# A change to a kernel

A Trainium2 kernel in raw Bass. Each change is traced through the code before it is run; then its result is given, and at the end why.

## The inputs

From the reference program:

~~~python
D_MODEL = 1024
BATCH = 1
SEQ = 256
DEPTH = 2
DEC_BATCH = 8
DEC_SEQ = 8
PAST_LEN = 1024
PAGE_SIZE = 128
N_A_LAYERS = DEPTH // 2
SSM_GROUP = 16
N_GROUPS = D_MODEL // SSM_GROUP
SSM_STATE = 64
DT_MIN = 1e-3
DT_MAX = 1e-1
N_HEADS = 16
HEAD_DIM = D_MODEL // N_HEADS
N_KV_HEADS = 4
GQA_GROUP = N_HEADS // N_KV_HEADS
CMP_BLOCK = 32
CMP_STRIDE = 16
CMP_HIDDEN = 2 * HEAD_DIM
SEL_BLOCK = 64
N_SEL = 16
WINDOW = 512
WIN_QBLOCK = 128
SEL_QBLOCK = 32
ROPE_THETA = 10000.0
D_FF = 2816
CONV_WIDTH = 3
EPS = 1e-6
NEG = -1e30
kernel_name = 'yoco_s5_nsa_convffn_step'
~~~

The reference program's inputs, by name, type and shape:

~~~text
x_prompt: float32 [1, 256, 1024]
x_sample: float32 [8, 8, 1024]
cache_nsa_paged: float32 [80, 128, 4, 4, 64]
cache_nsa_window: float32 [8, 512, 2, 4, 64]
state_ssm_re: float32 [1, 8, 64, 64]
state_ssm_im: float32 [1, 8, 64, 64]
state_ffn_conv: float32 [2, 8, 2, 5632]
page_table: int32 [8, 8]
c_prompt: float32 [1, 1024]
c_sample: float32 [8, 1024]
norm_pre: float32 [2, 2, 1024]
norm_post: float32 [2, 2, 1024]
w_mod: float32 [2, 2, 1024, 3072]
b_mod: float32 [2, 2, 3072]
ssm_lam_re: float32 [1, 64, 64]
ssm_lam_im: float32 [1, 64, 64]
ssm_log_dt: float32 [1, 64]
ssm_b_re: float32 [1, 64, 64, 16]
ssm_b_im: float32 [1, 64, 64, 16]
ssm_c_re: float32 [1, 64, 16, 64]
ssm_c_im: float32 [1, 64, 16, 64]
ssm_d: float32 [1, 1024]
w_glu: float32 [1, 1024, 1024]
b_glu: float32 [1, 1024]
ffn_w_up: float32 [2, 1024, 5632]
ffn_conv_w: float32 [2, 3, 5632]
ffn_conv_b: float32 [2, 5632]
ffn_w_down: float32 [2, 2816, 1024]
norm_kv: float32 [1024]
w_mod_kv: float32 [1024, 2048]
b_mod_kv: float32 [2048]
w_kv: float32 [1024, 1536]
cmp_pe: float32 [2, 32, 64]
cmp_w1: float32 [2, 2048, 128]
cmp_b1: float32 [2, 128]
cmp_w2: float32 [2, 128, 64]
w_qg: float32 [1, 1024, 1072]
w_o: float32 [1, 1024, 1024]
~~~

## The kernel

This version passes the check below. Parts that the changes do not touch are left out, as marked.

~~~python
from contextlib import ExitStack
import concourse.bass as bass
from concourse import mybir
P = 128
D, SEQ, DB, DS, PAST, PAGE = 1024, 256, 8, 8, 1024, 128
NH, KVH, GQA, HD = 16, 4, 4, 64
T = SEQ + DB * DS
NB = 1 + DB
KT = D // P
ST = 32
FT = 22
NPG = PAST // PAGE
WIN = 512
NC, NCP = 63, 15
# ... lines 15 to 20 left out
RING = 3
# ... lines 22 to 30 left out
VEC = [("norm_pre", 32), ("norm_post", 32), ("norm_kv", 8), ("b_mod", 112), ("ssm_d", 8), ("b_glu", 8),
# ... lines 32 to 37 stand in the diff
    AX = mybir.AxisListType.X
    ctx = ExitStack()
    with ctx:
        sems = {}
        def S(name):
            if name not in sems:
                sems[name] = ctx.enter_context(nc.semaphore(name))
            return sems[name]
        def sb(name, cols, dt=F32, rows=P):
# ... lines 47 to 58 stand in the diff
        vc = sb("vc", NB * 256)[:, :].rearrange("p (b n) -> p b n", b=NB)
        cmp_bias = sb("cmp_bias", 2)[:, :]
        eps = sb("eps", 1)[:, :]
# ... lines 62 to 68 stand in the diff
            return PS[:, i, :]
        def table(t, cols):
            out, at = {}, 0
# ... lines 72 to 75 left out
        C = table(consts, CONST)
        V = table(vec, VEC)
        ident = C["ident"]
# ... lines 79 to 83 left out
        def carver():
            at = [0]
            def carve(cols):
                v = arena[:, at[0]:at[0] + cols]
                at[0] += cols
                assert at[0] <= AR, at[0]
                return v
            return carve
        carve = carver()
# ... lines 93 to 96 left out
        HG = carve(2 * KVH * NC).rearrange("p (s h n) -> p s h n", s=2, h=KVH)
        E = carve(2 * ST * 32).rearrange("p (e s n) -> p e s n", e=2, s=ST)
# ... lines 99 to 108 stand in the diff
        decay4, t1, t2, z = unit(decay), unit(t1f), unit(t2f), unit(zf)
        VS = [unit(v) for v in VSf]
# ... lines 111 to 114 left out
        h0 = t2f[:, 0:512].rearrange("p (e s b) -> p e s b", e=2, s=ST)
# ... lines 116 to 145 stand in the diff
        rt1 = PT[:, 0:T]
# ... lines 147 to 163 left out
        stream, place = [], {}
        def add_chunk(name, loads, used_by, used_at):
            place[name] = len(stream)
            stream.append((name, loads, used_by, used_at))
        def whole(src):
            n = src.shape[-1]
            return [(lambda s, n=n: s[:, 0:n], src, None)]
        units = 2 * 8
        for j in range(6):
            add_chunk(f"mod{j}", whole(dram["w_mod"][j]), "mod_mm", j + 1)
        mod_of_unit = []
# ... lines 175 to 181 left out
        mod_bank = [5, 6, 5, 6, 5, 6] + [5] * 22
# ... lines 183 to 188 left out
        def ffn_chunks(l):
            for j in range(11):
                add_chunk(f"up{l}_{j}", whole(dram["w_up"][11 * l + j]), f"up{l}_mm", 2 * j + 2)
            for j in range(8):
                add_chunk(f"down{l}_{j}", whole(dram["w_down"][8 * l + j]), f"down{l}_mm", j + 1)
        ffn_chunks(0)
# ... lines 195 to 203 stand in the diff
            loads.append((lambda s: s[:, 2048:3072], dram["win_k"][b], None))
            add_chunk(f"k{b}", loads, "s_mm", NPJ + b + 1)
        def v_chunk(b):
            loads = [(lambda s, j=j: s[:, 256 * j:256 * j + 256], "pool_v", NPG * b + j) for j in range(NPG)]
# ... lines 208 to 217 left out
        landed = []
        slot_count = [0] * RING
        for n, (_, loads, _, _) in enumerate(stream):
            slot_count[n % RING] += 16 * len(loads)
            landed.append(slot_count[n % RING])
        def arrived(eng, name):
            n = place[name]
# ... lines 225 to 232 stand in the diff
        NV = [(5 if kind == "sample" else 3) for kind, _, _ in jobs]
        NPR = [(2 if kind == "sample" else 9) for kind, _, _ in jobs]
# ... lines 235 to 241 stand in the diff
        def _(sp):
            def page(i):
                return sp.value_load(pages[0:1, i:i + 1], min_val=0, max_val=dram["pool_v"].shape[0] - 1)
            def chunk(name):
                n = place[name]
                _, loads, _, _ = stream[n]
                if n >= RING:
                    _, _, used_by, used_at = stream[n - RING]
# ... lines 250 to 291 left out
                                 ).then_inc(S(f"xt{u % 2}_in"), 16)
# ... lines 293 to 298 stand in the diff
            for n in range(first_after, len(stream)):
                name = stream[n][0]
                chunk(name)
                if name == "kv0":
                    sp.wait_ge(S("conv_rows0"), 2 * FT)
# ... lines 304 to 310 stand in the diff
            sp.wait_ge(S("conv_rows1"), 2 * FT)
            sp.dma_start(dram["out_conv"][1], conv_rows.rearrange("p j a b r -> p (j a b r)")).then_inc(S("out_conv"), 16)
            sp.wait_ge(S("x_done3"), KT + 1)
            sp.dma_start(dram["out_y"], x).then_inc(S("out_y"), 16)
            sp.wait_ge(S("out_ssm"), 16)
            sp.wait_ge(S("out_conv"), 32)
            sp.wait_ge(S("out_kv"), 16)
# ... lines 318 to 331 stand in the diff
                    if k == 0:
# ... lines 333 to 336 left out
                mm.then_inc(S("sum"), 1)
# ... lines 338 to 368 stand in the diff
            for q in range(16):
# ... lines 370 to 386 left out
            def hidden(u):
                e = u // DB
                if u % DB == 0:
                    pe.wait_ge(S("w1_in"), 16 * (e + 1))
                    if e == 1:
                        pe.wait_ge(S("hid_ev"), u)
                    for l in range(16):
                        mm = pe.matmul(PS[:, 6, 500:501], w1[:, l, :], pe_[:, e, l:l + 1], start=(l == 0), stop=(l == 15))
                    mm.then_inc(S("pb_mm"), 1)
                    pe.wait_ge(S("pb_ev"), e + 1)
                pe.wait_ge(S(f"xt{u % 2}_in"), 16 * NPG * (u // 2 + 1))
                if u >= 1:
                    pe.wait_ge(S("hid_ev"), u)
                for l in range(16):
                    mm = pe.matmul(PS[:, 6, 0:KVH * NC], w1[:, l, :], XT[:, u % 2, :, l:l + 8 * (NC - 1) + 1:8],
                                   start=(l == 0), stop=(l == 15))
                mm.then_inc(S("hid_mm"), 1)
# ... lines 404 to 415 left out
            def outputs_of(u):
# ... lines 417 to 423 left out
                        mm = pe.matmul(PS[r:r + 32, 4, 0:T], CX[:, e, 2 * u + i, :], VS[u % 2][:, i, e, :], start=(e == 0), stop=(e == 1))
# ... lines 425 to 448 stand in the diff
                pe.matmul(PS[:, 4 + i % 2, 0:T], C["rot"], src, start=True, stop=True).then_inc(S("rope_mm"), 1)
            pe.wait_ge(S("kv_ev"), 12)
# ... lines 451 to 453 left out
            for e in range(2):
                for hd in range(KVH):
                    for par in range(2):
                        hp = hd % 2
# ... lines 458 to 466 left out
            pe.wait_ge(S("hp_ev"), 2)
# ... lines 468 to 470 left out
            mm.then_inc(S("pkc_mm"), 1)
# ... lines 472 to 507 stand in the diff
            pe.wait_ge(S("gate_ev"), 1)
# ... lines 509 to 549 left out
            def turned(j):
                kind, a, qt = jobs[j]
                sc = SC[j % 2]
                pe.wait_ge(S("p_ready"), before(NPR, j + 1))
                if kind == "prompt":
                    K = P * (qt + 1)
                    cols = [[(base + g * K + P * kt, P) for g in range(GQA)] for base in (0, 1024) for kt in range(qt + 1)]
                    cols.append([(2048 + NCP * g, NCP) for g in range(GQA)])
                    groups = [[(sc[:, c:c + n], n) for c, n in grp] for grp in cols]
# ... lines 559 to 570 stand in the diff
                    mm.then_inc(S("tr_mm"), 1)
            def values(j):
                kind, a, qt = jobs[j]
                if j >= 1:
                    pe.wait_ge(S("o_ev"), before(NOE, j))
                pe.wait_ge(S("tr_ev"), evacs_before[j + 1])
                if kind == "prompt":
                    hp = a % 2
                    out = PS[64 * hp:64 * hp + 64, 7, :]
                    ops = [(VT[:, kt, 256 * sl + HD * a:256 * sl + HD * a + HD], P) for sl in range(2) for kt in range(qt + 1)]
# ... lines 581 to 583 left out
                else:
                    vs = arrived(pe, f"v{a}")
# ... lines 586 to 592 stand in the diff
                                           start=(n == 0), stop=(n == len(ops) - 1))
                mm.then_inc(S("pv_mm"), 1)
            scores(0)
            for j in range(len(jobs)):
                if j + 1 < len(jobs):
# ... lines 598 to 605 stand in the diff
            sums(8)
        @block.scalar
        def _(act):
            def squares(r, src, ready, count):
                act.wait_ge(S(ready), count)
                act.activation(h[:, 0:4, :], src[:, 0:4, :], ACT.Square).then_inc(S("sqa"), 1)
            def root(r):
# ... lines 613 to 621 stand in the diff
                for m in range(4):
                    tile = mod_tile[j] + m
                    act.activation(mod[:, tile, :], PS[:, mod_bank[j], NB * m:NB * m + NB], ACT.Identity,
                                   bias=b_mod[:, tile:tile + 1]).then_inc(S("mod_ev"), 1)
            def tiles_out(tag, dst, n, ev, scale=1.0, banks=(0, 1, 2, 3)):
                for m in range(n):
                    act.wait_ge(S(f"{tag}_mm"), m + 1)
                    act.activation(dst[:, m, :], PS[:, banks[m % len(banks)], 0:T], ACT.Copy, scale=scale).then_inc(S(ev), 1)
            def ffn(l):
                act.wait_ge(S(f"ext_zero{l}"), 3)
                for j in range(FT):
# ... lines 633 to 639 left out
                    act.activation(e[:, :, 2:2 + SEQ], pair[:, :, 0:SEQ], ACT.Copy).then_inc(S(f"up_ev{l}"), 1)
                    act.activation(e[:, :, 2 + SEQ:].rearrange("p a (b r) -> p a b r", b=DB)[:, :, :, 2:],
                                   pair[:, :, SEQ:T].rearrange("p a (b r) -> p a b r", b=DB), ACT.Copy).then_inc(S(f"up_ev{l}"), 1)
# ... lines 643 to 663 stand in the diff
            act.activation(pr["mag"], pr["lrdt"], ACT.Exp).then_inc(S("mag"), 1)
            act.wait_ge(S("phases"), 2)
            act.activation(E[:, 1], phase_sin, ACT.Sin, scale=TWO_PI_IN).then_inc(S("trig"), 1)
            act.activation(E[:, 0], phase_cos, ACT.Sin, scale=TWO_PI_IN).then_inc(S("trig"), 1)
# ... lines 668 to 676 left out
            def hidden(u):
                e = u // DB
                if u % DB == 0:
                    act.wait_ge(S("pb_mm"), e + 1)
                    act.activation(cmp_bias[:, e:e + 1], PS[:, 6, 500:501], ACT.Identity, bias=V["cmp_b1"][:, e:e + 1]).then_inc(S("pb_ev"), 1)
                    act.wait_ge(S("pb_ev"), e + 1)
                act.wait_ge(S("hid_mm"), u + 1)
                if u >= 2:
                    act.wait_ge(S("kc_mm"), u - 1)
                act.activation(HG[:, u % 2].rearrange("p h n -> p (h n)"), PS[:, 6, 0:KVH * NC], ACT.Gelu_apprx_tanh,
                               bias=cmp_bias[:, e:e + 1]).then_inc(S("hid_ev"), 1)
# ... lines 688 to 694 left out
            def last_states(u):
                act.wait_ge(S("s_ready"), u + 1)
                v = VS[u % 2]
                act.activation(FS[:, 2 * u:2 * u + 2, :, 0], v[:, :, :, SEQ - 1], ACT.Copy).then_inc(S("last_states"), 1)
                act.activation(FS[:, 2 * u:2 * u + 2, :, 1:], v[:, :, :, SEQ + DS - 1::DS], ACT.Copy).then_inc(S("last_states"), 1)
            def gelu(f):
# ... lines 701 to 713 stand in the diff
            last_states(units - 1)
# ... lines 715 to 731 left out
            tiles_out("kv", KV, 12, "kv_ev")
            for e in range(2):
                act.wait_ge(S("pair_mm"), e + 1)
                act.activation(XP[:, KVH * e:KVH * e + KVH, :].rearrange("p h n -> p (h n)"), bank(e), ACT.Copy).then_inc(S("pair_ev"), 1)
            for e in range(2):
                act.wait_ge(S("pcmp_mm"), e + 1)
                act.activation(HP[:, e, :], PS[:, 2 + e, 0:KVH * NCP], ACT.Gelu_apprx_tanh, bias=cmp_bias[:, e:e + 1]).then_inc(S("hp_ev"), 1)
# ... lines 739 to 753 stand in the diff
                sc, s = SC[j % 2], j % 2
# ... lines 755 to 757 left out
                if kind == "prompt":
                    K = P * (qt + 1)
# ... lines 760 to 764 left out
                else:
                    for i, v in enumerate((sc[:, 0:1032], sc[:, 1032:1552])):
                        act.activation(v, v, ACT.Exp, bias=nmax[:, s, i:i + 1], accum_out=ssum[:, s, i:i + 1]).then_inc(S("exp"), 1)
                for n in range(NG[j]):
                    G = groups_before[j] + n
                    act.wait_ge(S("tr_mm"), G + 1)
# ... lines 771 to 777 stand in the diff
                        rows = NCP if kind == "prompt" and n == NG[j] - 1 else P
                        act.activation(PT[0:rows, 512 * n:512 * n + 512], PS[0:rows, bk, :], ACT.Copy).then_inc(S("tr_ev"), 1)
                act.wait_ge(S("pv_mm"), j + 1)
                if kind == "prompt":
                    hh, hp = a // 2, a % 2
# ... lines 783 to 801 left out
        def _(pool):
            pool.memset(eps, EPS).then_inc(S("eps"), 1)
            pool.memset(BX, 0.0).then_inc(S("zeroed"), 1)
# ... lines 805 to 810 stand in the diff
# ... lines 811 to 824 left out
                    pool.tensor_tensor(grid(pt1), fine(x1), coarse(x2), ALU.mult).then_inc(S("pool_chain"), 1)
                    pool.tensor_tensor(grid(pt2), fine(y1), coarse(y2), ALU.mult).then_inc(S("pool_chain"), 1)
# ... lines 827 to 877 left out
        def _(dve):
            chain, posted = [0], {}
            def link(ins):
                chain[0] += 1
                ins.then_inc(S("dve_chain"), 1)
                dve.wait_ge(S("dve_chain"), chain[0])
            def post(ins, name, own=True):
                posted[name] = posted.get(name, 0) + 1
                ins.then_inc(S(name), 1)
                if own:
                    dve.wait_ge(S(name), posted[name])
            def tt(out, a, b, op):
                return dve.tensor_tensor(out, a, b, op)
# ... lines 891 to 895 left out
            def samples(v):
                return v[:, :, SEQ:T].rearrange("p k (b t) -> p k b t", b=DB)
# ... lines 898 to 907 stand in the diff
# ... lines 908 to 915 left out
            def norm_weights(tile, pre, post_):
# ... lines 917 to 919 left out
                if post_ is not None:
                    g_ = mod[:, tile + 16:tile + 24, :]
                    link(tt(g_, g_, post_.unsqueeze(2).broadcast_to([P, KT, NB]), ALU.mult))
            def ts(out, a, s1, s2, op0, op1=None):
# ... lines 924 to 951 stand in the diff
            post(tt(pr["lrdt"], lr, pr["dt"], ALU.mult), "lrdt")
# ... lines 953 to 986 left out
            link(tt(pr["z_re"], pr["u"], pr["v"], ALU.add))
# ... lines 988 to 993 stand in the diff
# ... lines 994 to 1015 left out
            dve.wait_ge(S("x_in"), 16)
# ... lines 1017 to 1020 left out
# ... lines 1021 to 1026 stand in the diff
            def sine(s):
# ... lines 1028 to 1032 left out
            for u in range(units):
# ... lines 1034 to 1051 left out
                link(tt(v[:, :, 0, :], t1[:, :, 0, :], t2[:, :, 1, :], ALU.subtract))
# ... lines 1053 to 1072 stand in the diff
            inverse(3)
            added(3, 40, 1)
# ... lines 1075 to 1080 stand in the diff
                link(tt(dst, src, C["cos"], ALU.mult))
                post(tt(dst, dst, rt1, ALU.add), "roped")
            for i, m in enumerate((4, 5, 8, 9)):
# ... lines 1084 to 1089 stand in the diff
            dve.wait_ge(S("spread_mm"), 1)
# ... lines 1091 to 1119 left out
            for j, (kind, a, qt) in enumerate(jobs):
# ... lines 1121 to 1126 left out
                if kind == "prompt":
                    K = P * (qt + 1)
# ... lines 1129 to 1156 left out
                if kind == "prompt":
# ... lines 1158 to 1161 left out
                    for br in (1, 2):
                        for g in range(GQA):
                            i = 4 * br + g
                            post(ts(views[br][:, g, :], views[br][:, g, :], fac[:, s, i:i + 1], None, ALU.mult), "p_ready", own=False)
# ... lines 1166 to 1171 stand in the diff
            added(6, 64, 2)
# ... lines 1173 to 1178 stand in the diff
            inverse(8)
            added(8, 88, 3)
def _weight_chunks(w, group):
    K, M = w.shape
    kt, mt = K // P, M // P
# ... lines 1184 to 1193 left out
    half = HD // 2
# ... lines 1195 to 1284 left out
    up = pairs(i["ffn_w_up"])
# ... lines 1286 to 1296 left out
    conv = o["out_conv"].reshape(2, P, FT, 2, NB, 2).transpose(0, 4, 5, 3, 2, 1).reshape(2, NB, 2, 2 * FT * P)
# ... lines 1298 to 1312 left out
    dram = {n: nc.dram_tensor(n, a.shape, _mybir.dt.from_np(a.dtype), kind="ExternalInput").ap() for n, a in arrays.items()}
    for n, shape in _OUTS.items():
        dram[n] = nc.dram_tensor(n, shape, _mybir.dt.float32, kind="ExternalOutput").ap()
# ... lines 1316 to 1318 left out
~~~

## The check

Each version is built for the chip and then run in the instruction-level simulator with its race detector on. The run must end, and the outputs must be finite and agree with the reference within bounds. A version can fail by a data race, a semaphore race, a deadlock, NaN or inf, wrong values, a read of memory that it has not written, or a refusal by the build. The simulator fills memory that was never written with NaN and refuses most reads of bytes that still belong to an earlier tile.

## Change 1, to the kernel above

~~~diff
--- before.py
+++ after.py
@@ -32,6 +32,7 @@
        ("conv_w", 264), ("conv_b", 88), ("cmp_pe", 32), ("cmp_b1", 2), ("cmp_w2", 128)]
 def build_step(nc, dram):
     F32 = mybir.dt.float32
+    BF16 = mybir.dt.bfloat16
     I32 = mybir.dt.int32
     ALU = mybir.AluOpType
     ACT = mybir.ActivationFunctionType
@@ -47,12 +48,20 @@
             return ctx.enter_context(nc.sbuf_tensor(name, [rows, cols], dt))
         consts = sb("consts_sb", sum(n for _, n in CONST))
         vec = sb("vec_sb", sum(n for _, n in VEC))
-        x = sb("x_sb", KT * T)[:, :].rearrange("p (k t) -> p k t", t=T)
-        h = sb("h_sb", KT * T)[:, :].rearrange("p (k t) -> p k t", t=T)
+        x_sb, h_sb = sb("x_sb", KT * T), sb("h_sb", KT * T)
+        x = x_sb[:, :].rearrange("p (k t) -> p k t", t=T)
+        h = h_sb[:, :].rearrange("p (k t) -> p k t", t=T)
+        def parts(v, n):
+            return v.bitcast(BF16).rearrange("p (k e t) -> p k e t", k=n, e=2)
+        hb = parts(h_sb[:, :], KT)
         wk = sb("wk_sb", KT * T)[:, :].rearrange("p (k t) -> p k t", t=T)
         ring = sb("ring", RING * SLOT)[:, :].rearrange("p (s n) -> p s n", n=SLOT)
+        ring_hi = ring.rearrange("p s n -> p (s n)").bitcast(BF16).rearrange("p (s n e) -> p s n e", s=RING, e=2)[:, :, :, 1]
+        lo = sb("lo", 2 * 1024)[:, :].bitcast(BF16).rearrange("p (s n) -> p s n", s=2)
         mod = sb("mod", 112 * NB)[:, :].rearrange("p (m b) -> p m b", b=NB)
-        silc = sb("silc", KT * NB)[:, :].rearrange("p (k b) -> p k b", b=NB)
+        silc_sb = sb("silc", 2 * KT * NB)
+        silc = silc_sb[:, 0:KT * NB].rearrange("p (k b) -> p k b", b=NB)
+        silb = silc_sb[:, KT * NB:].bitcast(BF16).rearrange("p (e k b) -> p e k b", e=2, b=NB)
         rinv = sb("rinv", T)[:, :]
         rroot = sb("rroot", T)[:, :]
         kcT = sb("kcT", NB * 2 * NC)[:, :].rearrange("p (b e n) -> p b e n", b=NB, e=2)
@@ -62,7 +71,7 @@
         conv_rows = sb("conv_rows", 2 * FT * 2 * NB)[:, :].rearrange("p (j a b r) -> p j a b r", a=2, b=NB, r=2)
         pages = sb("pages", DB * NPG, I32, rows=1)
         prefix = sb("prefix_sb", 2 * FT * 2 * DB)[:, :].rearrange("p (j a b r) -> p j a b r", a=2, b=DB, r=2)
-        AR = 23400
+        AR = 20850
         arena = sb("arena", AR)
         PS = ctx.enter_context(nc.psum_tensor("PS", [P, 8, 512], F32))
         def bank(i):
@@ -99,10 +108,12 @@
         AH = carve(2 * ST * DB).rearrange("p (e s b) -> p e s b", e=2, s=ST)
         FS = carve(ST * 2 * NB).rearrange("p (s e b) -> p s e b", s=ST, e=2)
         SP_ = carve(24 * ST).rearrange("p (i s) -> p i s", s=ST)
-        TC = carve(2 * 2 * T).rearrange("p (s i t) -> p s i t", s=2, i=2)
-        TS = carve(2 * 2 * T).rearrange("p (s i t) -> p s i t", s=2, i=2)
+        TC = x_sb[:, 0:4 * T].rearrange("p (s i t) -> p s i t", s=2, i=2)
+        TS = x_sb[:, 4 * T:8 * T].rearrange("p (s i t) -> p s i t", s=2, i=2)
         decay = carve(4 * T)
-        t1f, t2f, zf = carve(4 * T), carve(4 * T), wk[:, 4:8, :].rearrange("p k t -> p (k t)")
+        t12 = carve(8 * T)
+        gb = parts(t12, KT)
+        t1f, t2f, zf = t12[:, 0:4 * T], t12[:, 4 * T:], wk[:, 4:8, :].rearrange("p k t -> p (k t)")
         VSf = [carve(4 * T), wk[:, 0:4, :].rearrange("p k t -> p (k t)")]
         def unit(v):
             return v.rearrange("p (i e t) -> p i e t", i=2, e=2)
@@ -116,30 +127,33 @@
         phase_sin = wk[:, 0:4, :].rearrange("p k t -> p (k t)")[:, 0:1024].rearrange("p (s n) -> p s n", n=32)
         phase_cos = wk[:, 4:8, :].rearrange("p k t -> p (k t)")[:, 0:1024].rearrange("p (s n) -> p s n", n=32)
         phase_tmp = t1f[:, 0:1024].rearrange("p (s n) -> p s n", n=32)
-        sig = t1f[:, 0:2 * T].rearrange("p (s t) -> p s t", s=2)
+        sig = VSf[0][:, 0:2 * T].rearrange("p (s t) -> p s t", s=2)
         lam = SP_[:, 0:2, :]
         ldt = SP_[:, 2, :]
         NP_ = ["dt", "lrdt", "th", "k", "thr", "phi", "phi_hi", "phi_lo", "mag", "a_re", "a_im", "den", "u", "v", "w", "z_re", "z_im",
                "zl_re", "zl_im", "q"]
         pr = {n: SP_[:, 3 + i, :] for i, n in enumerate(NP_)}
         carve = carver()
-        U = carve(FT * T).rearrange("p (j t) -> p j t", t=T)
+        U = parts(carve(FT * T), FT)
+        UF = carve(3 * T).rearrange("p (s t) -> p s t", s=3)
         XE = carve(3 * 2 * EXT).rearrange("p (s a t) -> p s a t", s=3, a=2)
         CV = carve(3 * 2 * CW).rearrange("p (s a t) -> p s a t", s=3, a=2)
         SG = carve(3 * CW).rearrange("p (s t) -> p s t", s=3)
         carve = carver()
         KV = carve(12 * T).rearrange("p (m t) -> p m t", t=T)
-        Qr = carve(KT * T).rearrange("p (m t) -> p m t", t=T)
+        qr_sb = carve(KT * T)
+        ob = parts(qr_sb, KT)
+        Qr = qr_sb.rearrange("p (m t) -> p m t", t=T)
         Qp = wk
         O = h
         QBr = carve(2 * DB * P).rearrange("p (e b n) -> p e b n", e=2, b=DB)
         SC1 = carve(2108)
         QBp = SC1[:, 0:2048].rearrange("p (e b n) -> p e b n", e=2, b=DB)
-        VN = carve(DB * 512).rearrange("p (b n) -> p b n", b=DB)
         VT = carve(2 * 512).rearrange("p (k n) -> p k n", k=2)
         SC0 = carve(2108)
         SC = [SC0, SC1]
         PT = carve(2560)
+        VN = PT[:, 1920:2432]
         small = carve(1390)
         XP = SC0[:, 0:1024].rearrange("p (h n) -> p h n", h=8)
         HP = SC0[:, 1024:1144].rearrange("p (s n) -> p s n", s=2)
@@ -195,9 +209,9 @@
         for j in range(3):
             add_chunk(f"kv{j}", whole(dram["w_kv"][j]), "kv_mm", 4 * j + 4)
         add_chunk("w1", [(lambda s, e=e: s[:, 2048 * e:2048 * e + 2048], dram["cmp_w1"][e], None) for e in range(2)], "pcmp_mm", 2)
+        add_chunk("gate", whole(dram["w_gate"]), "gate_mm", 3)
         for j in range(2):
             add_chunk(f"q{j}", whole(dram["w_q"][j]), "q_mm", 4 * j + 4)
-        add_chunk("gate", whole(dram["w_gate"]), "gate_mm", 3)
         def k_chunk(b):
             loads = [(lambda s, j=j: s[:, 0:2048].rearrange("p (e n) -> p e n", e=2)[:, :, PAGE * j:PAGE * j + PAGE],
                       "pool_k", NPG * b + j) for j in range(NPG)]
@@ -225,8 +239,8 @@
             eng.wait_ge(S(f"ring{n % RING}"), landed[n])
             return ring[:, n % RING, :]
         jobs = [("prompt", hd, qt) for hd in range(KVH) for qt in range(2)] + [("sample", b, 0) for b in range(DB)]
-        NG = [(4 if kind == "sample" else 3 + 2 * qt) for kind, _, qt in jobs]
-        NE = [(5 if kind == "sample" else n) for (kind, _, _), n in zip(jobs, NG)]
+        NG = [(5 if kind == "sample" else 3 + 2 * qt) for kind, _, qt in jobs]
+        NE = [(6 if kind == "sample" else n) for (kind, _, _), n in zip(jobs, NG)]
         groups_before = [sum(NG[:j]) for j in range(len(jobs) + 1)]
         evacs_before = [sum(NE[:j]) for j in range(len(jobs) + 1)]
         NX = [(2 if kind == "sample" else 12) for kind, _, _ in jobs]
@@ -235,7 +249,16 @@
         NOE = [(2 if kind == "sample" else 1) for kind, _, _ in jobs]
         def before(counts, j):
             return sum(counts[:j])
+        pieces = {}
+        for name, loads, _, _ in stream:
+            if name[0:3] in ("mod", "glu") or name[0:2] in ("up", "kv") or name[0] in "qo" or name[0:4] == "down":
+                for half in range(2):
+                    pieces[name, half] = len(pieces)
+        piece_list = list(pieces)
+        def piece_tiles(name):
+            return 11 if name[0:4] == "down" else 16
         nth_norm = {r: n + 1 for n, r in enumerate((0, 1, 2, 3, 4, 6, 7, 8))}
+        nth_split = {r: n + 1 for n, r in enumerate((2, 4, 5, 7))}
         nth_mod = {r: n + 1 for n, r in enumerate((0, 2, 4, 5, 7))}
         block = ctx.enter_context(nc.Block())
         @block.sync
@@ -293,6 +316,8 @@
             for j in range(2):
                 chunk(f"glu{j}")
             sp.dma_start(prefix, dram["prefix"][0].rearrange("p (j a b r) -> p j a b r", a=2, b=DB, r=2)).then_inc(S("prefix_in"), 16)
+            sp.wait_ge(S("s_ready"), units)
+            sp.dma_start(x, dram["x"]).then_inc(S("x_in"), 16)
             sp.wait_ge(S("last_states"), 2 * units)
             sp.dma_start(dram["out_ssm"], FS.rearrange("p s e b -> p (s e b)")).then_inc(S("out_ssm"), 16)
             first_after = place["up0_0"]
@@ -304,7 +329,7 @@
                     sp.dma_start(dram["out_conv"][0], conv_rows.rearrange("p j a b r -> p (j a b r)")).then_inc(S("out_conv"), 16)
                     sp.wait_ge(S("prefixed0"), FT)
                     sp.dma_start(prefix, dram["prefix"][1].rearrange("p (j a b r) -> p j a b r", a=2, b=DB, r=2)).then_inc(S("prefix_in"), 16)
-                if name == "q0":
+                if name == "gate":
                     sp.wait_ge(S("roped"), 4)
                     sp.wait_ge(S("kv_ev"), 12)
                     sp.dma_start(dram["out_kv"], KV).then_inc(S("out_kv"), 16)
@@ -318,14 +343,25 @@
             sp.wait_ge(S("out_y"), 16)
         @block.tensor
         def _(pe):
+            def product(out, name, tile, hi, low, start, stop):
+                n, per = place[name], piece_tiles(name)
+                p = pieces[name, tile // per]
+                if tile % per == 0:
+                    pe.wait_ge(S("lo_ready"), p + 1)
+                w = ring_hi[:, n % RING, P * tile:P * tile + P]
+                wl = lo[:, p % 2, P * (tile % per):P * (tile % per) + P]
+                mm = pe.matmul(out, wl, hi, start=start, stop=False)
+                if tile % per == per - 1:
+                    mm.then_inc(S("lo_used"), 1)
+                pe.matmul(out, w, hi, start=False, stop=False)
+                return pe.matmul(out, w, low, start=False, stop=stop)
             def modulation(j):
-                w = arrived(pe, f"mod{j}").rearrange("p (m k n) -> p m k n", m=4, k=KT)
                 if j >= 2:
                     pe.wait_ge(S("mod_ev"), 4 * (j - 1) if j < 6 else 4 * j)
                 for m in range(4):
                     for k in range(KT):
-                        mm = pe.matmul(PS[:, mod_bank[j], NB * m:NB * m + NB], w[:, m, k, :],
-                                       silc[:, k, :], start=(k == 0), stop=(k == KT - 1))
+                        mm = product(PS[:, mod_bank[j], NB * m:NB * m + NB], f"mod{j}", KT * m + k, silb[:, 0, k, :], silb[:, 1, k, :],
+                                     k == 0, k == KT - 1)
                 mm.then_inc(S("mod_mm"), 1)
             def sums(r):
                 for k in range(KT):
@@ -338,31 +374,35 @@
             def h_ready(r):
                 pe.wait_ge(S("hp"), KT * nth_mod[r])
                 pe.wait_ge(S("hs"), nth_mod[r])
-            def dense(tag, chunks, kt, rhs, per, banks, ev):
+            def dense(tag, chunks, kt, src, per, banks, ev, ready):
                 m = 0
                 for name in chunks:
-                    w = arrived(pe, name)[:, 0:per * kt * P].rearrange("p (m k n) -> p m k n", m=per, k=kt)
                     for i in range(per):
                         if m >= len(banks):
                             pe.wait_ge(S(ev), m - len(banks) + 1)
                         for k in range(kt):
-                            mm = pe.matmul(PS[:, banks[m % len(banks)], 0:T], w[:, i, k, :], rhs(k), start=(k == 0), stop=(k == kt - 1))
+                            if m == 0:
+                                pe.wait_ge(S(ready[0]), ready[1] + k + 1)
+                            mm = product(PS[:, banks[m % len(banks)], 0:T], name, kt * i + k, src[:, k, 0, :], src[:, k, 1, :],
+                                         k == 0, k == kt - 1)
                         mm.then_inc(S(f"{tag}_mm"), 1)
                         m += 1
+            def split_of(r):
+                return "h_lo", KT * (nth_split[r] - 1)
             def ffn(l):
-                h_ready((2, 7)[l])
+                ready = split_of((2, 7)[l])
                 for j in range(FT):
-                    w = arrived(pe, f"up{l}_{j // 2}").rearrange("p (m k n) -> p m k n", m=4, k=KT)
                     if j >= 3:
                         pe.wait_ge(S(f"up_ev{l}"), 2 * (j - 2))
                     for a in range(2):
                         for k in range(KT):
-                            mm = pe.matmul(PS[:, 2 * (j % 3) + a, 0:T], w[:, 2 * (j % 2) + a, k, :], h[:, k, :],
-                                           start=(k == 0), stop=(k == KT - 1))
+                            if j == 0 and a == 0:
+                                pe.wait_ge(S(ready[0]), ready[1] + k + 1)
+                            mm = product(PS[:, 2 * (j % 3) + a, 0:T], f"up{l}_{j // 2}", 16 * (j % 2) + KT * a + k,
+                                         hb[:, k, 0, :], hb[:, k, 1, :], k == 0, k == KT - 1)
                     mm.then_inc(S(f"up{l}_mm"), 1)
-                pe.wait_ge(S(f"u_done{l}"), 2 * FT)
-                dense(f"down{l}", [f"down{l}_{j}" for j in range(8)], FT, lambda k: U[:, k, :], 1, (0, 1, 2, 3), f"down{l}_ev")
-            pe.wait_ge(S("silc"), 1)
+                dense(f"down{l}", [f"down{l}_{j}" for j in range(8)], FT, U, 1, (0, 1, 2, 3), f"down{l}_ev", (f"u_lo{l}", 0))
+            pe.wait_ge(S("silb"), 2)
             for j in range(6):
                 modulation(j)
             pe.wait_ge(S("bx_done"), 4)
@@ -425,24 +465,22 @@
                 mm.then_inc(S("y_mm"), 1)
             for u in range(units):
                 inputs_of(u)
+                hidden(u)
                 modulation(mod_of_unit[u][0])
-                hidden(u)
-                for j in mod_of_unit[u][1:]:
-                    modulation(j)
                 if u >= 1:
                     compressed(u - 1)
                     outputs_of(u - 1)
+                for j in mod_of_unit[u][1:]:
+                    modulation(j)
             compressed(units - 1)
             outputs_of(units - 1)
-            pe.wait_ge(S("g_ready"), KT)
-            dense("glu", ["glu0", "glu1"], KT, lambda k: h[:, k, :], 4, (0, 1, 2, 3), "glu_ev")
+            dense("glu", ["glu0", "glu1"], KT, gb, 4, (0, 1, 2, 3), "glu_ev", ("g_lo", 0))
             sums(1)
             sums(2)
             ffn(0)
             sums(3)
             sums(4)
-            h_ready(4)
-            dense("kv", ["kv0", "kv1", "kv2"], KT, lambda k: h[:, k, :], 4, (0, 1, 2, 3), "kv_ev")
+            dense("kv", ["kv0", "kv1", "kv2"], KT, hb, 4, (0, 1, 2, 3), "kv_ev", split_of(4))
             def rotated(i, src):
                 if i >= 2:
                     pe.wait_ge(S("rope_read"), i - 1)
@@ -472,36 +510,26 @@
             for hd in range(KVH):
                 mm = pe.matmul(PS[0:NCP, 7, HD * hd:HD * hd + HD], hp_[:, 1, hd, :], w2[:, 1, :], start=True, stop=True)
             mm.then_inc(S("pkc_mm"), 1)
-            for n in range(2 + DB):
-                bk = (0, 1, 2, 3)[n % 4]
-                if n < 4:
-                    pe.wait_ge(S("pair_ev"), 2)
-                    pe.wait_ge(S("hp_ev"), 2)
-                else:
-                    pe.wait_ge(S("vt_ev"), n - 3)
+            pe.wait_ge(S("hp_ev"), 2)
+            for n in range(2):
                 for sl in range(2):
                     for hh in range(2):
-                        src = KV[:, (6, 10)[sl] + hh, :]
                         at = 256 * sl + P * hh
-                        if n < 2:
-                            mm = pe.transpose(PS[:, bk, at:at + P], src[:, P * n:P * n + P], ident)
-                        else:
-                            c = SEQ + DS * (n - 2)
-                            mm = pe.transpose(PS[0:DS, bk, at:at + P], src[:, c:c + DS], ident)
+                        mm = pe.transpose(PS[:, n, at:at + P], KV[:, (6, 10)[sl] + hh, P * n:P * n + P], ident)
                 mm.then_inc(S("vt_mm"), 1)
             h_ready(5)
-            pe.wait_ge(S("vt_ev"), 2 + DB)
-            dense("q", ["q0", "q1"], KT, lambda k: h[:, k, :], 4, (0, 1, 2, 3), "q_ev")
             wg = arrived(pe, "gate")[:, 0:KT * 3 * NH].rearrange("p (k n) -> p k n", k=KT)
             pe.wait_ge(S("pkc_ev"), 2)
             for k in range(KT):
-                mm = pe.matmul(PS[0:3 * NH, 7, 0:DB * DS], wg[:, k, :], h[:, k, SEQ:T], start=(k == 0), stop=(k == KT - 1))
+                mm = pe.matmul(PS[0:3 * NH, 7, 0:DB * DS], wg[:, k, :], wk[:, k, SEQ:T], start=(k == 0), stop=(k == KT - 1))
             mm.then_inc(S("gate_mm"), 1)
             for qt in range(2):
                 at = 64 + 3 * NH * qt
                 for k in range(KT):
-                    mm = pe.matmul(PS[:, 7, at:at + 3 * NH], h[:, k, P * qt:P * qt + P], wg[:, k, :], start=(k == 0), stop=(k == KT - 1))
+                    mm = pe.matmul(PS[:, 7, at:at + 3 * NH], wk[:, k, P * qt:P * qt + P], wg[:, k, :], start=(k == 0), stop=(k == KT - 1))
                 mm.then_inc(S("gate_mm"), 1)
+            pe.wait_ge(S("vt_ev"), 2)
+            dense("q", ["q0", "q1"], KT, hb, 4, (0, 1, 2, 3), "q_ev", split_of(5))
             for i in range(4, 12):
                 pe.wait_ge(S("q_ev"), i - 3)
                 rotated(i, Qp[:, i - 4, :])
@@ -559,12 +587,14 @@
                 else:
                     groups = [[(sc[:, c + P * i:c + P * i + P], P) for i in range(4)] for c in (0, 512, 1032)]
                     groups.append([(sc[:, 1024:1032], DS), (sc[:, 1544:1552], DS), (PC[:, a, 0:NC], NC)])
+                    new = slice(SEQ + DS * a, SEQ + DS * a + DS)
+                    groups.append([(KV[:, m, new], DS) for m in (6, 7, 10, 11)])
                 for n, grp in enumerate(groups):
                     G = groups_before[j] + n
                     if G >= 2:
                         jj = max(i for i in range(len(jobs)) if groups_before[i] <= G - 2)
                         k = G - 2 - groups_before[jj]
-                        done = evacs_before[jj] + k + 1 + (1 if k == 3 and jobs[jj][0] == "sample" else 0)
+                        done = evacs_before[jj] + k + 1 + (1 if k >= 3 and jobs[jj][0] == "sample" else 0)
                         pe.wait_ge(S("tr_ev"), done)
                     for i, (src, rows) in enumerate(grp):
                         mm = pe.transpose(PS[0:rows, 5 + G % 2, P * i:P * i + P], src, ident)
@@ -586,7 +616,7 @@
                     for hh in range(2):
                         hc = P * hh
                         ops = [(vs[:, 256 * c + hc:256 * c + hc + P], P) for c in range(12)]
-                        ops += [(VN[0:DS, a, 256 * sl + hc:256 * sl + hc + P], DS) for sl in range(2)]
+                        ops += [(VN[0:DS, 256 * sl + hc:256 * sl + hc + P], DS) for sl in range(2)]
                         ops.append((vc[0:NC, a, hc:hc + P], NC))
                         for n, (lhs, rows) in enumerate(ops):
                             mm = pe.matmul(PS[:, 7, 64 * hh:64 * hh + 64], lhs, PT[0:rows, P * n + 64 * hh:P * n + 64 * hh + 64],
@@ -598,8 +628,7 @@
                     scores(j + 1)
                 turned(j)
                 values(j)
-            pe.wait_ge(S("o_ev"), before(NOE, len(jobs)))
-            dense("o", ["o0", "o1"], KT, lambda k: O[:, k, :], 4, (0, 1, 2, 3), "o_ev2")
+            dense("o", ["o0", "o1"], KT, ob, 4, (0, 1, 2, 3), "o_ev2", ("o_lo", 0))
             sums(6)
             sums(7)
             ffn(1)
@@ -613,9 +642,10 @@
                 act.wait_ge(S("sum"), nth_norm[r])
                 act.activation(rroot, PS[:, 7, 0:T], ACT.Sqrt, scale=1.0 / D, bias=eps).then_inc(S("root"), 1)
             def modulated(r, tile):
+                dst = h if r == 0 else wk
                 for k in range(KT):
                     act.wait_ge(S("scaled"), KT * (nth_mod[r] - 1) + k + 1)
-                    act.activation(h[:, k, 0:SEQ], h[:, k, 0:SEQ], ACT.Identity, bias=mod[:, tile + k, 0:1],
+                    act.activation(dst[:, k, 0:SEQ], dst[:, k, 0:SEQ], ACT.Identity, bias=mod[:, tile + k, 0:1],
                                    scale=mod[:, tile + 8 + k, 0:1]).then_inc(S("hp"), 1)
             def modulation(j):
                 act.wait_ge(S("mod_mm"), j + 1)
@@ -643,21 +673,30 @@
                     act.wait_ge(S(f"up_ev{l}"), 2 * j + 2)
                     act.wait_ge(S(f"prefixed{l}"), j + 1)
                     if j >= 3:
-                        act.wait_ge(S(f"u_done{l}"), 2 * (j - 2))
+                        act.wait_ge(S(f"u_mul{l}"), 2 * (j - 2))
                     for a in range(2):
                         m = 2 * j + a
                         act.activation(CV[:, s, a, :], e[:, a, 0:CW], ACT.Identity, bias=conv_b[:, l, m:m + 1],
                                        scale=conv_w[:, l, m, 0:1]).then_inc(S(f"conv0_{l}"), 1)
                     if j >= 1:
                         gate_of(l, j - 1)
+                    if j >= 2:
+                        high_of(l, j - 2)
                 gate_of(l, FT - 1)
+                high_of(l, FT - 2)
+                high_of(l, FT - 1)
                 tiles_out(f"down{l}", wk, KT, f"down{l}_ev")
+            def high_of(l, j):
+                act.wait_ge(S(f"u_mul{l}"), 2 * j + 2)
+                act.activation(U[:, j, 0, :], UF[:, j % 3, :], ACT.Copy).then_inc(S(f"u_hi{l}"), 1)
             def gate_of(l, j):
                 act.wait_ge(S(f"conv2_{l}"), 2 * j + 2)
                 act.activation(SG[:, j % 3, :], CV[:, j % 3, 1, :], ACT.Silu).then_inc(S(f"sg{l}"), 1)
             act.wait_ge(S("eps"), 1)
             act.wait_ge(S("c_in"), 16)
             act.activation(silc, silc, ACT.Silu).then_inc(S("silc"), 1)
+            act.wait_ge(S("silc"), 1)
+            act.activation(silb[:, 0], silc, ACT.Copy).then_inc(S("silb"), 1)
             act.wait_ge(S("params_in"), 64)
             act.activation(pr["dt"], ldt, ACT.Exp).then_inc(S("dt"), 1)
             act.wait_ge(S("lrdt"), 1)
@@ -701,13 +740,13 @@
                 act.wait_ge(S("y_read"), f + 1)
                 act.activation(h[:, f, :], h[:, f, :], ACT.Gelu_apprx_tanh).then_inc(S("g_ready"), 1)
             for u in range(units):
+                hidden(u)
                 modulation(mod_of_unit[u][0])
-                hidden(u)
-                for j in mod_of_unit[u][1:]:
-                    modulation(j)
                 if u >= 1:
                     compressed(u - 1)
                     last_states(u - 1)
+                for j in mod_of_unit[u][1:]:
+                    modulation(j)
                 if u >= 3 and u % 2 == 1:
                     gelu((u - 3) // 2)
             compressed(units - 1)
@@ -739,15 +778,14 @@
             act.wait_ge(S("pkc_mm"), 2)
             act.activation(kcT[:, DB, :, 0:NCP], PS[:, 6, 0:2 * NCP].rearrange("p (e n) -> p e n", e=2), ACT.Copy).then_inc(S("pkc_ev"), 1)
             act.activation(vc[0:NCP, DB, :], PS[0:NCP, 7, 0:KVH * HD], ACT.Copy).then_inc(S("pkc_ev"), 1)
-            for n in range(2 + DB):
+            for n in range(2):
                 act.wait_ge(S("vt_mm"), n + 1)
-                dst, rows = (VT[:, n, :], P) if n < 2 else (VN[0:DS, n - 2, :], DS)
-                act.activation(dst, PS[0:rows, n % 4, :], ACT.Copy).then_inc(S("vt_ev"), 1)
+                act.activation(VT[:, n, :], bank(n), ACT.Copy).then_inc(S("vt_ev"), 1)
             modulated(5, 48)
-            tiles_out("q", Qp, KT, "q_ev", scale=HD ** -0.5)
             act.wait_ge(S("gate_mm"), 3)
             act.activation(gf[0:3 * NH, :], PS[0:3 * NH, 7, 0:DB * DS], ACT.Sigmoid).then_inc(S("gate_ev"), 1)
             act.activation(gp, PS[:, 7, 64:64 + 6 * NH].rearrange("p (k n) -> p k n", k=2), ACT.Sigmoid).then_inc(S("gate_ev"), 1)
+            tiles_out("q", Qp, KT, "q_ev", scale=HD ** -0.5)
             act.wait_ge(S("c_shift"), 1)
             act.activation(PC[:, :, 0:NC], PC[:, :, 0:NC], ACT.Exp).then_inc(S("c_exp"), 1)
             for j, (kind, a, qt) in enumerate(jobs):
@@ -771,7 +809,9 @@
                     if n == 0 and j >= 1:
                         act.wait_ge(S("pv_mm"), j)
                     bk = 5 + G % 2
-                    if kind == "sample" and n == 3:
+                    if kind == "sample" and n == 4:
+                        act.activation(VN[0:DS, :], PS[0:DS, bk, :], ACT.Copy).then_inc(S("tr_ev"), 1)
+                    elif kind == "sample" and n == 3:
                         act.activation(PT[0:DS, 1536:1792], PS[0:DS, bk, 0:256], ACT.Copy).then_inc(S("tr_ev"), 1)
                         act.activation(PT[0:NC, 1792:1920], PS[0:NC, bk, 256:384], ACT.Copy).then_inc(S("tr_ev"), 1)
                     else:
@@ -805,6 +845,7 @@
             pool.memset(CX, 0.0).then_inc(S("zeroed"), 1)
             pool.wait_ge(S("trig"), 2)
             pool.wait_ge(S("mag"), 1)
+            pool.wait_ge(S("hs"), 1)
             run = C["scan_run"]
             n_tab = [0]
             def tab(ins):
@@ -898,10 +939,32 @@
             def per_sample(tile):
                 return mod[:, tile:tile + KT, 1:NB].unsqueeze(3).broadcast_to([P, KT, DB, DS])
             def modulated(r, tile):
+                dst = h if r == 0 else wk
+                link(tt(dst[:, :, SEQ:T], x[:, :, SEQ:T], rinv[:, SEQ:T].unsqueeze(1).broadcast_to([P, KT, DB * DS]), ALU.mult))
+                link(tt(samples(dst), samples(dst), per_sample(tile + 8), ALU.mult))
+                post(tt(samples(dst), samples(dst), per_sample(tile), ALU.add), "hs")
                 for k in range(KT):
-                    post(tt(h[:, k, :], x[:, k, :], rinv, ALU.mult), "scaled", own=(k == KT - 1))
-                link(tt(samples(h), samples(h), per_sample(tile + 8), ALU.mult))
-                post(tt(samples(h), samples(h), per_sample(tile), ALU.add), "hs")
+                    post(tt(dst[:, k, 0:SEQ], x[:, k, 0:SEQ], rinv[:, 0:SEQ], ALU.mult), "scaled", own=(k == KT - 1))
+            def split(dst, src, k, name):
+                link(dve.tensor_copy(dst[:, k, 0, :], src[:, k, :]))
+                post(tt(dst[:, k, 1, :], src[:, k, :], dst[:, k, 0, :], ALU.subtract), name, own=False)
+            def split_modulated(r):
+                for k in range(KT):
+                    dve.wait_ge(S("hp"), KT * (nth_mod[r] - 1) + k + 1)
+                    split(hb, wk, k, "h_lo")
+            made = [0]
+            def low_parts(count=1):
+                for _ in range(count):
+                    p = made[0]
+                    made[0] += 1
+                    name, half = piece_list[p]
+                    n, cols = place[name], P * piece_tiles(name)
+                    dve.wait_ge(S(f"ring{n % RING}"), landed[n])
+                    if p >= 2:
+                        dve.wait_ge(S("lo_used"), p - 1)
+                    c = cols * half
+                    post(tt(lo[:, p % 2, 0:cols], ring[:, n % RING, c:c + cols], ring_hi[:, n % RING, c:c + cols], ALU.subtract),
+                         "lo_ready", own=False)
             def added(r, tile, i):
                 for k in range(KT):
                     ins = tt(wk[:, k, :], wk[:, k, :], rinv, ALU.mult)
@@ -924,28 +987,38 @@
                 return dve.tensor_scalar(out, a, s1, s2, op0, op1) if op1 is not None else dve.tensor_scalar(out, a, s1, s2, op0)
             def ffn(l):
                 for j in range(FT):
+                    low_parts()
                     s = j % 3
                     for k in (1, 2):
                         for a in range(2):
                             m = 2 * j + a
-                            if k == 1:
-                                dve.wait_ge(S(f"conv0_{l}"), 2 * j + a + 1)
-                            else:
-                                dve.wait_ge(S(f"conv1_{l}"), 2 * j + a + 1)
+                            dve.wait_ge(S(f"conv{k - 1}_{l}"), 2 * j + a + 1)
                             post(dve.scalar_tensor_tensor(out=CV[:, s, a, :], in0=XE[:, s, a, k:k + CW], scalar=conv_w[:, l, m, k:k + 1],
                                                           in1=CV[:, s, a, :], op0=ALU.mult, op1=ALU.add), f"conv{k}_{l}", own=False)
                     if j >= 1:
-                        product(l, j - 1)
-                product(l, FT - 1)
-            def product(l, j):
+                        gated(l, j - 1)
+                    if j >= 2:
+                        low_of(l, j - 2)
+                gated(l, FT - 1)
+                low_of(l, FT - 2)
+                low_of(l, FT - 1)
+                low_parts(16 if l == 0 else 14)
+            def gated(l, j):
                 s = j % 3
                 dve.wait_ge(S(f"sg{l}"), j + 1)
-                post(tt(U[:, j, 0:SEQ], CV[:, s, 0, 0:SEQ], SG[:, s, 0:SEQ], ALU.mult), f"u_done{l}", own=False)
-                a_, g_ = CV[:, s, 0, :], SG[:, s, :]
-                o_ = U[:, j, SEQ:T]
-                post(tt(o_.rearrange("p (b t) -> p b t", b=DB), every_ten(a_), every_ten(g_), ALU.mult), f"u_done{l}", own=False)
+                if j >= 3:
+                    dve.wait_ge(S(f"u_lo{l}"), j - 2)
+                post(tt(UF[:, s, 0:SEQ], CV[:, s, 0, 0:SEQ], SG[:, s, 0:SEQ], ALU.mult), f"u_mul{l}", own=False)
+                post(tt(UF[:, s, SEQ:T].rearrange("p (b t) -> p b t", b=DB), every_ten(CV[:, s, 0, :]), every_ten(SG[:, s, :]), ALU.mult),
+                     f"u_mul{l}")
+            def low_of(l, j):
+                dve.wait_ge(S(f"u_hi{l}"), j + 1)
+                post(tt(U[:, j, 1, :], UF[:, j % 3, :], U[:, j, 0, :], ALU.subtract), f"u_lo{l}")
             def every_ten(v):
                 return v[:, CW - 10 * DB:CW].rearrange("p (b t) -> p b t", t=DS + 2)[:, :, 2:]
+            dve.wait_ge(S("silb"), 1)
+            post(tt(silb[:, 1], silc, silb[:, 0], ALU.subtract), "silb", own=False)
+            low_parts(2)
             dve.wait_ge(S("params_in"), 64)
             lr, li = lam[:, 0, :], lam[:, 1, :]
             dve.wait_ge(S("dt"), 1)
@@ -988,6 +1061,7 @@
             link(tt(pr["u"], pr["a_im"], pr["zl_re"], ALU.mult))
             link(tt(pr["v"], pr["q"], pr["zl_im"], ALU.mult))
             link(tt(pr["z_im"], pr["u"], pr["v"], ALU.subtract))
+            low_parts(10)
             dve.wait_ge(S("bc_in"), 48)
             dve.wait_ge(S("zeroed"), 2)
             m1 = phase_sin.rearrange("p s n -> p (s n)")[:, 0:512].rearrange("p (s c) -> p s c", s=ST)
@@ -1021,6 +1095,7 @@
             g_post = V["norm_post"].rearrange("p (s k) -> p s k", s=4)
             norm_weights(0, g_pre[:, 0], g_post[:, 0])
             inverse(0)
+            low_parts(2)
             modulated(0, 0)
             def cosine(s):
                 return TC[:, s].unsqueeze(2).broadcast_to([P, 2, 2, T])
@@ -1053,20 +1128,31 @@
                 post(tt(v[:, :, 1, :], t1[:, :, 1, :], t2[:, :, 0, :], ALU.add), "s_ready")
                 if u >= 2 and u % 2 == 0:
                     y_read((u - 2) // 2)
+                low_parts(2 * len(mod_of_unit[u][1:]))
+                if u + 1 < units:
+                    low_parts(2)
+            low_parts(2)
             y_read(7)
             dve.wait_ge(S("mod_ev"), 112)
             for i, tile in ((1, 24), (2, 48), (3, 72)):
                 norm_weights(tile, g_pre[:, i], g_post[:, i])
             norm_weights(96, V["norm_kv"], None)
+            for k in range(KT):
+                dve.wait_ge(S("g_ready"), k + 1)
+                split(gb, h, k, "g_lo")
             for m in range(KT):
+                if m in (2, 4, 6, 7):
+                    low_parts()
                 dve.wait_ge(S("glu_ev"), m + 1)
                 post(tt(wk[:, m, :], h[:, m, :], sig[:, m % 2, :], ALU.mult), "wk_done", own=(m == KT - 1))
             squares(1, wk)
             inverse(1)
+            dve.wait_ge(S("x_in"), 32)
             added(1, 16, 0)
             squares(2, x)
             inverse(2)
             modulated(2, 24)
+            split_modulated(2)
             ffn(0)
             dve.wait_ge(S("down0_ev"), KT)
             squares(3, wk)
@@ -1075,6 +1161,8 @@
             squares(4, x)
             inverse(4)
             modulated(4, 96)
+            split_modulated(4)
+            low_parts(6)
             def rope(i, src, dst):
                 dve.wait_ge(S("rope_mm"), i + 1)
                 post(tt(rt1, PS[:, 4 + i % 2, 0:T], C["sin"], ALU.mult), "rope_read")
@@ -1084,6 +1172,8 @@
                 rope(i, KV[:, m, :], KV[:, m, :])
             dve.wait_ge(S("kv_mm"), 12)
             modulated(5, 48)
+            split_modulated(5)
+            low_parts(2)
             for m in range(KT):
                 dve.wait_ge(S("q_ev"), m + 1)
                 rope(4 + m, Qp[:, m, :], Qr[:, m, :])
@@ -1166,6 +1256,12 @@
                 else:
                     post(ts(sc[:, 0:1032], sc[:, 0:1032], fac[:, s, 0:1], None, ALU.mult), "p_ready", own=False)
                     post(ts(sc[:, 1032:1552], sc[:, 1032:1552], fac[:, s, 1:2], None, ALU.mult), "p_ready", own=False)
+            low_parts(2)
+            dve.wait_ge(S("o_ev"), before(NOE, len(jobs)))
+            dve.wait_ge(S("pv_mm"), len(jobs))
+            for k in range(KT):
+                split(ob, O, k, "o_lo")
+            low_parts(4)
             dve.wait_ge(S("o_ev2"), KT)
             squares(6, wk)
             inverse(6)
@@ -1173,6 +1269,7 @@
             squares(7, x)
             inverse(7)
             modulated(7, 72)
+            split_modulated(7)
             ffn(1)
             dve.wait_ge(S("down1_ev"), KT)
             squares(8, wk)
~~~

### Trace

**Step 1. The hunks in order.**
- Buffers: `hb` is a bf16 view of `h_sb`; `ring_hi` is the upper halfwords of `ring`; `lo` has two 2048-element slots; `silb` is added.
- `AR` goes from 23400 to 20850. `TC` and `TS` leave the arena for `x_sb`. `gb` lies over `t1f`/`t2f`, `sig` moves to `VSf[0]`, and `UF`, `ob` and `VN` in `PT[:, 1920:2432]` are new.
- Stream: `gate` goes before `q0`. Sample jobs get a fifth transpose group, so `NG` is 5 and `NE` is 6. `pieces` and `nth_split` are added.
- Sync: waits `s_ready` 16, reloads `x`, and increments `x_in` again.
- PE: `product` makes three matmuls per tile, with `lo_ready` and `lo_used`. `dense`, `ffn`, gate and unit orders change.
- ACT: `modulated` writes `wk` for r > 0; `high_of` and `silb` are added; orders match PE.
- Pool: one added `wait_ge(S("hs"), 1)`.
- DVE: `modulated` is reordered, and `split`, `low_parts`, `gated` and `low_of` are added.

**Step 2. Space.** The attention arena sums to 3840+2560+2048+2108+1024+2108+2560+1390 = 17638 columns, under 20850. Outside the arena, `lo` adds 2048 and `silc` 72, while `AR` gives back 2550. The total shrinks. The first carver has undisclosed members, but `assert at[0] <= AR` covers it; its exact total cannot be formed.

**Step 3. The `lo` slots.** Piece 0 writes slot 0 and piece 1 slot 1. Piece 2 waits `lo_used` >= 1, which is set by the low matmul of piece 0's last tile. PE enters piece p after `lo_ready` >= p+1. Can a ring slot be refilled while DVE reads it? The refill waits for a chunk's last matmul, which waited for the DVE subtraction. That closes it. The low matmul's `start=True` opens each group, and the other two have `start=False`.

**Step 4. Piece counts.** Is every piece made, and in time?
- Modulation: 2+10 = 12 for mod0..5. The `low_parts(2)` before `modulated(0, 0)` and the units then make 2 for each of 22 mods, 44 in all.
- Glu: 2+4 = 6, so two are up0 pieces. At m=6 piece up0/0 needs the third glu piece used, which is PE m=5. That needs `glu_ev` >= 2, already passed.
- `ffn(0)`: 22+16 = 38, with 2 made before. 22 up + 16 down + 2 kv = 40, which agrees.
- kv: 6 pieces, 2 ahead. `low_parts(6)` reaches two q pieces, `low_parts(2)` the other two. Then 2+4 = 6 gives four o pieces and two up1. `ffn(1)`: 22+14 = 36 with 2 ahead = 38 = 22+16. The counts agree.

**Step 5. Does `low_parts(10)` block ACT?** It needs PE to get through mod0..4, and PE at j=2 waits for `mod_ev`. ACT may first wait for `phases` and `lrdt`. `z_re` and `a_im` appear to be computed from the trigonometric results, so DVE has posted `phases` before this call; the posting lines are left out, and nothing printed contradicts that order.

**Step 6. Unit loop.** For u=2, PE runs hidden(2), the first mod, compressed(1), outputs(1), then the remaining mods. DVE's `y_read(0)` needs outputs(1), which needs only the first mod's pieces, made at the end of u=1. The last trip is followed by `low_parts(2)` for glu0. No cycle appears.

**Step 7. FFN pipeline.** At j=5, ACT waits `u_mul` >= 6 (gated 0..2), runs conv0, `gate_of(4)` and `high_of(3)`. `high_of(3)` waits `u_mul` >= 8, posted by gated(3) in DVE's trip 4. DVE's `low_of(3)` waits `u_hi` >= 4. `UF` slot reuse at gated(4) waits `u_lo` >= 2, after ACT's read of slot 1. At the end, `low_of(20)` and `low_of(21)` follow gated(21), matching ACT's tail.

**Step 8. `TC`/`TS` over `x`.** `TC` now covers x tiles 0..3 and `TS` tiles 4..7. Before the first table write, all first-norm reads of `x` must have finished. Pool's guard is:

`pool.wait_ge(S("hs"), 1)`

What does `hs` = 1 cover? In the new DVE `modulated(0, 0)`:
1. `link(tt(dst[:, :, SEQ:T], x[:, :, SEQ:T], ...))`, the sample columns;
2. a multiply on `dst`;
3. `post(tt(samples(dst), ..., ALU.add), "hs")`, so `hs` becomes 1;
4. for k = 0..7, `post(tt(dst[:, k, 0:SEQ], x[:, k, 0:SEQ], rinv[:, 0:SEQ], ALU.mult), "scaled", own=(k == KT - 1))`.

The eight reads of the prompt columns of `x` come after the post that frees Pool. In the old code the `scaled` loop preceded `hs`, so the wait would have covered all of them. Here it covers only columns 256..319 of each tile.

Pool then builds tables. The printed products go to `pt1` and `pt2`, and table stores into `TC`/`TS` follow. Step index 0 has `TC[:, 0]` over x tiles 0 and 1 and `TS[:, 0]` over tiles 4 and 5, all 320 columns each. DVE still reads tiles 0..7, columns 0..255. Neither printed wait before the tables, `trig` 2 and `mag` 1, says anything about `scaled`. The Trainium skill's architecture page says engines run in parallel and synchronise only through semaphores, so nothing printed orders these accesses. Lines 811 to 824 are left out, but the printed guard for this overlay is `hs` alone.

**Step 9. Remaining reuse of `x`.** Sync reloads `x` after `s_ready` 16, after DVE's last table reads in unit 15; DVE waits `x_in` >= 32 before `added(1, 16, 0)`. That part closes.

**Step 10. Other overlays.** `gb` is written after DVE's last use of `t1`/`t2`. `sig` in `VSf[0]` is written by ACT after glu matmuls, behind outputs(14) on PE. `ob` is written after `pv_mm` 16, past the last scores reading `Qr`. `VN` is written in group 4, after group 0's wait on `pv_mm` j. `Qp` = `wk` is refilled after `gate_mm` 3 and after `h_lo` for every k. These close.

**Step 11. Weighing.** The piece counts, slots and late overlays hold. The fault found is the Pool table write into `x_sb` against DVE's `scaled` reads, released by a semaphore posted too early. It is met in the prologue, before any value can be compared. A data race between Pool and DVE on `x_sb` is expected; were it missed, corrupted normalised inputs would be the fallback.

Verdict before the run: it fails with a data race (chance of passing: 9 in 100).

### Result

The version failed with a data race.

~~~text
RaceCondition: Single-core race (core 0)
WRITE(x_sb) without proper synchronization with prior op READ(x_sb) which is DVE instruction #76, but this WRITE is only synchronized with DVE instructions through #75.
Prior Instruction I-14929 : DVE TensorTensor wait:S[hs]>=1 out=[dt.float32@h_sb_set:[[2560, 128], [1, 256]]] in=[dt.float32@x_sb_set:[[2560, 128], [1, 256]], dt.float32@rinv_set:[[320, 128], [1, 256]]] op=AluOpType.mult  update:S[scaled]++1
Current Instruction I-14270 :  PL TensorTensor wait:S[pool_chain]>=2 out=[dt.float32@x_sb_set:[[2560, 128], [320, 2], [1, 256]]] in=[dt.float32@arena_set+19768:[[20850, 128], [1, 512]], dt.float32@arena_set+20280:[[20850, 128], [1, 512]]] op=AluOpType.subtract  update:S[pool_chain]++1
~~~

## Trying a fix

Step 8 found this: `hs` reaches 1 before DVE #76, the first `scaled` read of `x_sb`; Pool's subtract is synchronised only through #75. Pool needs `scaled` at `KT`. Apart from that, Sync must issue `q0` before waiting for `roped`, since `low_parts(6)` needs it before `rope`.

~~~diff
--- before.py
+++ after.py
@@ -330,5 +330,5 @@
                     sp.wait_ge(S("prefixed0"), FT)
                     sp.dma_start(prefix, dram["prefix"][1].rearrange("p (j a b r) -> p j a b r", a=2, b=DB, r=2)).then_inc(S("prefix_in"), 16)
-                if name == "gate":
+                if name == "q0":
                     sp.wait_ge(S("roped"), 4)
                     sp.wait_ge(S("kv_ev"), 12)
@@ -846,5 +846,5 @@
             pool.wait_ge(S("trig"), 2)
             pool.wait_ge(S("mag"), 1)
-            pool.wait_ge(S("hs"), 1)
+            pool.wait_ge(S("scaled"), KT)
             run = C["scan_run"]
             n_tab = [0]
~~~

The eighth `scaled` increment follows every first-norm read of `x`, so Pool is ordered behind them; later increments come after DVE's own wait. The second edit breaks a cycle that the race hid: four kv pieces leave two `q0` pieces in `low_parts(6)`, while Sync held `q0` until `roped` 4. Loading `q0` earlier needs only `kv2` used up. The left-out arena members and Pool waits remain the risk; a pass is likelier than not. Chance of passing: 77 in 100.

The patched version failed with a data race.

~~~text
PsumBankConflict: PSUM bank conflict (core 0): Activation READ(PS) and the earlier PE WRITE(PS) both use PSUM bank 0, partitions 0-31, and nothing orders them: the earlier instruction is PE instruction #4445 and engine Activation is only synchronized with PE instructions through #4440. Two engines may not access one 2048-byte PSUM bank within the same 32-partition quadrant at the same time, reads included and whether or not their bytes overlap (here partitions 0-127 on PE and 0-127 on Activation): the bank is one single-ported RAM per partition and the hardware does not arbitrate. On trn2 the NEFF runs to completion and NRT reports TRAINIUM_NC_ERROR_TYPE_PSUM_COLLISION (NRT_EXEC_COMPLETED_WITH_ERR, code 1004), a colliding read can return corrupted data and a colliding Activation or DVE write is mostly dropped; measured for every pairing of a PE write, an Activation read or write and a DVE read or write in one block, clean across quadrants and across banks. Order the two with a semaphore wait, or put them on different banks. (neuron-cc's scheduler fences such pairs, in a pass concours
~~~

### A second try, on top of the first

The first race is gone, and a fault that it hid shows, in text cut at its end. Activation's bank-0 read covers PE only through #4440, while PE's bank-0 write is #4445. Up tile 21 uses banks `2 * (21 % 3) + a`, 0 and 1; `down0` writes tile 0 to bank 0. `dense` skips `ev` for its first four tiles, and its `ready` wait asks only `u_lo0` >= 1 at k=0. The change deleted the `u_done` wait at `2 * FT`, which stood behind tile 21's evacuation. So #4440 is likely the last up matmul and #4445 the second of `down0`'s k=1 products. PE needs `up_ev` at `2 * FT` before `down`: this releases all up banks, in both layers, and keeps the per-k `u_lo` waits.

~~~diff
--- before.py
+++ after.py
@@ -402,4 +402,5 @@
                                          hb[:, k, 0, :], hb[:, k, 1, :], k == 0, k == KT - 1)
                     mm.then_inc(S(f"up{l}_mm"), 1)
+                pe.wait_ge(S(f"up_ev{l}"), 2 * FT)
                 dense(f"down{l}", [f"down{l}_{j}" for j in range(8)], FT, U, 1, (0, 1, 2, 3), f"down{l}_ev", (f"u_lo{l}", 0))
             pe.wait_ge(S("silb"), 2)
~~~

Activation posts `up_ev` twice per tile, so 44 means that every up bank has been read before `down` writes. Activation needs no `down` matmul to get there, and `low_parts` in the trips waits only for up pieces, so no cycle arises. The other starts hold: `rotated` waits `q_ev` 8 before the scores, and `o` follows `o_ev`. Later code, partly left out, has not yet been reached by a run, so some risk stays. Chance of passing: 75 in 100.

The patched version passed the check.

The pass confirms that the Pool, `q0` and `up_ev` edits suffice together in the simulator; the patched version was not run on a chip. No run tested the `q0` hunk alone, so that deadlock rests on the code. The patch cures both reported faults. The overlap that the `up_ev` wait removes, of `down` with tile 21's evacuation, was the conflict itself, and the `q0` hunk restores the test that stood there before change 1.

"waits only for up pieces" is false: trips 20 and 21 also await `down0_0`'s load. That load needs `up0_mm` 18, which waits for no `down` matmul, so there is still no cycle. Matching #4440 to a matmul guessed at left-out counts.

## Why change 1 failed

A wait on a semaphore covers only what is ordered before the increments that it waits for. The Trainium skill's architecture page has engines run in parallel and order themselves only by semaphores. Before the change both tables were carved from the arena, so neither lay over `x`. A chip could feed table values into the normalised input, with harm depending on timing (not run).

The second race turns on the bank rule, printed in its message: two engines may not be in one PSUM bank and quadrant at once, so PE's first `down` write to bank 0 must be ordered after Activation's last read of tile 21 there. A wait for an operand gives that order only if it implies the read. `u_done` at `2 * FT` did, since the products of tile 21 come after its evacuation; `u_lo` 1 concerns tile 0 alone.

The trace in hindsight. Step 8 decided it, naming the early `hs` and the eight later reads; the message confirms the order for the first of them, k = 0. The table stores, which are left out of the listing, are shown by the message's write to `x_sb`.

Step 4 counts the pieces rightly but is false on timing. Asking "in time?", it says "`low_parts(6)` reaches two q pieces". Two kv pieces are ahead, so four calls finish kv and the fifth waits for `q0`. Sync loads `q0` only after `roped` 4, which DVE posts after this call: a deadlock by the code. The patched version moves Sync's wait behind the load of `q0`. Step 1 left the move of that wait from `q0` to `gate` out of its list for Sync.

Step 7 follows the FFN pipeline to its end but leaves out the start of `down`, which enters bank 0 with no wait for the evacuation of up tile 21. The second run reported a bank-0 conflict, and the added `up_ev` wait was followed by a pass.

To carry over. When a buffer is laid over another, list every use of the old bytes and check that each is ordered before the first new write to them; a use that its engine issues after the post is not covered by a wait for that post. When an engine takes work ahead of its use, as with the low parts here, check that what it waits for, such as a chunk's load, does not itself wait for work that the engine does later. When one wait for a whole operand becomes a wait per piece, list what else the old wait ordered, PSUM banks included.
